# A change to a kernel

A Trainium2 kernel in Tile for eight cores. Each change is traced through the code before it is run; then its result is given, and at the end why.

## The inputs

From the reference program:

~~~python
D_MODEL = 1024
BATCH = 1
SEQ = 512
DEPTH = 1
DIFF_HEADS = 4
DIFF_QK_DIM = 64
DIFF_V_DIM = 2 * DIFF_QK_DIM
DIFF_WIDTH = DIFF_HEADS * DIFF_V_DIM
MOBA_HEADS = 8
MOBA_HEAD_DIM = 64
MOBA_WIDTH = MOBA_HEADS * MOBA_HEAD_DIM
MOBA_BLOCK = 256
MOBA_TOPK = 3
MOBA_Q_CHUNK = 16
MIX_WIDTH = DIFF_WIDTH + MOBA_WIDTH
IN_WIDTH = 4 * DIFF_WIDTH + 4 * MOBA_WIDTH
N_BUCKETS = 32
MAX_DISTANCE = 128
N_BIAS_HEADS = DIFF_HEADS + MOBA_HEADS
Q_BLOCK = 128
NORM_EPS = 1e-6
SUBLN_EPS = 1e-5
NEG = -1e30
kernel_name = "hymba_diff_moba_hybrid"
_drawn_inputs = setup_float32
def setup_float32(seed: int = 0) -> dict:
    key = jax.random.key(0)
    ks = jax.random.split(key, 8)
    x = jax.random.normal(ks[0], (BATCH, SEQ, D_MODEL), jnp.float32)
    norm_pre_g = 1.0 + 0.02 * jax.random.normal(ks[1], (DEPTH, D_MODEL), jnp.float32)
    w_in = jax.random.normal(ks[2], (DEPTH, D_MODEL, IN_WIDTH), jnp.float32) * D_MODEL ** -0.5
    diff_lambda = 0.1 * jax.random.normal(ks[3], (DEPTH, 4, DIFF_QK_DIM), jnp.float32)
    diff_subln_g = 1.0 + 0.02 * jax.random.normal(ks[4], (DEPTH, DIFF_V_DIM), jnp.float32)
    w_out = jax.random.normal(ks[5], (DEPTH, MIX_WIDTH, D_MODEL), jnp.float32) * MIX_WIDTH ** -0.5
    norm_post_g = 1.0 + 0.02 * jax.random.normal(ks[6], (DEPTH, D_MODEL), jnp.float32)
    rel_bias = 0.2 * jax.random.normal(ks[7], (N_BUCKETS, N_BIAS_HEADS), jnp.float32)
    return {"x": x, "norm_pre_g": norm_pre_g, "w_in": w_in, "diff_lambda": diff_lambda,
            "diff_subln_g": diff_subln_g, "w_out": w_out, "norm_post_g": norm_post_g,
            "rel_bias": rel_bias}
def setup_float32(seed=0):
    import zlib
    import numpy as np
    out = dict(_drawn_inputs(seed))
    spreads = {}
    factors = {'diff_lambda': 8.0, 'diff_subln_g': 4.119, 'norm_post_g': 3.88}
    for name, (base, spread) in spreads.items():
        noise = np.random.default_rng([zlib.crc32(name.encode()), seed]).standard_normal(out[name].shape)
        drawn = base * np.exp(spread * noise) if base else spread * noise
        out[name] = __import__('jax').numpy.asarray(drawn.astype(out[name].dtype))
    for name, factor in factors.items():
        out[name] = (out[name] * factor).astype(out[name].dtype)
    return out
def setup_inputs():
    return {k: jnp.asarray(v).astype(jnp.bfloat16) for k, v in setup_float32(0).items()}
~~~

## The kernel

This version passes the check below.

~~~python
import math
import numpy as np
from concourse import bass, mybir
F32 = mybir.dt.float32
BF16 = mybir.dt.bfloat16
ALU = mybir.AluOpType
ACT = mybir.ActivationFunctionType
GROUPS = [list(range(8))]
NEG = -1.0e30
N_BUCKETS, MAX_DISTANCE = 32, 128
def input_shard_spec():
    return {"w_in": (None, None, "core_a")}
def _bucket(n):
    n = np.maximum(n, 0)
    exact = N_BUCKETS // 2
    nf = np.maximum(n, 1).astype(np.float32)
    large = exact + (
        np.log(nf / np.float32(exact), dtype=np.float32)
        / np.float32(math.log(MAX_DISTANCE / exact))
        * np.float32(N_BUCKETS - exact)
    ).astype(np.int32)
    return np.where(n < exact, n, np.minimum(large, N_BUCKETS - 1))
def _bias_table():
    dist = np.arange(255, -128, -1)
    t = np.zeros((33, 383), np.float32)
    ok = dist >= 0
    t[_bucket(dist)[ok], np.nonzero(ok)[0]] += 1.0
    t[31, ok] -= 1.0
    t[32, ~ok] = 1.0
    return t
def _role_table():
    t = np.zeros((8, 27), np.float32)
    for r in range(8):
        diff = r < 4
        t[r, :3] = [-0.5, 1.0, 0.0] if diff else [0.0, 0.0, 1.0]
        for c in range(2):
            t[r, 3 + 12 * c + (r if diff else 2 * r - 4 + c)] = 1.0
    return t
def kernel(tc, ins, outs):
    with (
        tc.sbuf_pool(name="const", bufs=1) as cp,
        tc.sbuf_pool(name="work", bufs=2) as wp,
        tc.psum_pool(name="psA", bufs=4) as psA,
        tc.psum_pool(name="psP", bufs=2) as psP,
        tc.psum_pool(name="psO", bufs=2) as psO,
        tc.manual_schedule(),
    ):
        hT = [cp.tile([128, 2, 4, 8, 32], BF16, name=f"hT{c}") for c in range(2)]
        oT = [cp.tile([128, 8, 32], BF16, name=f"oT{c}") for c in range(2)]
        gat = [cp.tile([128, 8, 256], BF16, name=f"gat{c}") for c in range(2)]
        with tc.collective(
            replica_groups=GROUPS, shared_outs=[t[:] for t in hT + oT + gat], sems=8
        ) as cc:
            _body(tc, ins, outs[0], cp, wp, psA, psP, psO, cc, hT, oT, gat)
def _body(tc, ins, out, cp, wp, psA, psP, psO, cc, hT, oT, gat):
    nc = tc.nc
    x, w_in, w_out = ins["x"], ins["w_in"], ins["w_out"]
    bias_tab = nc.inline_tensor(_bias_table(), name="bias_tab")
    role_tab = nc.inline_tensor(_role_table(), name="role_tab")
    LAM0 = 0.8 - 0.6 * math.exp(0.0)
    AX = mybir.AxisListType.X
    def const(value, name, dtype=F32, shape=(128, 1)):
        t = cp.tile(list(shape), dtype, name=name)
        nc.vector.memset(t[:], value)
        return t
    xt = cp.tile([128, 2, 256], BF16, name="xt")
    w = cp.tile([128, 8, 4, 128], BF16, name="w")
    wo = cp.tile([128, 8, 1024], BF16, name="wo")
    w_view = w_in[0].rearrange("(n p h) (i c) -> p n (h i) c", n=4, h=2, i=4)
    def load_w(eng, col, n):
        eng.dma_start(
            out=w[:, 2 * n : 2 * n + 2].rearrange("p h i c -> p (h i) c"),
            in_=w_view[:, n, :, bass.ds(col, 128)],
        )
    pid_s = nc.sync.partition_id()
    pid_a = nc.scalar.partition_id()
    x_view = x[0].rearrange("(c r) (n f) -> n r c f", c=2, n=4)
    row0 = nc.sync.snap(pid_s * 32)
    for c in range(2):
        nc.sync.dma_start(out=xt[:, c, :], in_=x_view[:, bass.ds(row0, 32), c, :])
    col_a = nc.scalar.snap((pid_a % 4) * 128)
    load_w(nc.scalar, col_a, 0)
    g_pre = cp.tile([128, 8], BF16, name="g_pre")
    nc.sync.dma_start(
        out=g_pre[:].rearrange("p (n h) -> p n h", h=2),
        in_=ins["norm_pre_g"][0].rearrange("(n p h) -> p n h", n=4, h=2),
        allow_slow_non_contiguous=True,
    )
    col_s = nc.sync.snap((pid_s % 4) * 128)
    load_w(nc.sync, col_s, 1)
    role = cp.tile([128, 27], F32, name="role")
    nc.sync.dma_start(out=role[:], in_=role_tab[bass.ds(pid_s, 1), :].broadcast_to([128, 27]))
    relb = cp.tile([32, 12], BF16, name="relb")
    nc.sync.dma_start(out=relb[:], in_=ins["rel_bias"][:, :])
    btab = cp.tile([33, 383], F32, name="btab")
    nc.sync.dma_start(out=btab[:], in_=bias_tab[:])
    load_w(nc.sync, col_s, 2)
    load_w(nc.sync, col_s, 3)
    lamp = cp.tile([128, 4, 64], BF16, name="lamp")
    nc.sync.dma_start(out=lamp[:], in_=ins["diff_lambda"][0:1].broadcast_to([128, 4, 64]))
    subg = cp.tile([128, 1], BF16, name="subg")
    nc.sync.dma_start(
        out=subg[:], in_=ins["diff_subln_g"][0:1, :].rearrange("o p -> p o"),
        allow_slow_non_contiguous=True,
    )
    gpost = cp.tile([128, 256], BF16, name="gpost")
    for n in range(4):
        nc.sync.dma_start(
            out=gpost[32 * n : 32 * n + 32, :],
            in_=ins["norm_post_g"][0:1, 256 * n : 256 * n + 256].broadcast_to([32, 256]),
        )
    ones = const(1.0, "ones", BF16, (128, 128))
    one = const(1.0, "one")
    nc.scalar.preload_act_table_set("natural_log_exp_and_others")
    ident = cp.tile([128, 128], BF16, name="ident")
    nc.gpsimd.affine_select(
        out=ident[:], in_=ones[:], pattern=[[-1, 128]], compare_op=ALU.is_equal,
        fill=0.0, base=0, channel_multiplier=1,
    )
    junkw = const(0.0, "junkw", BF16, (128, 512))
    eps6 = const(1e-6, "eps6")
    eps5 = const(1e-5, "eps5")
    mean = const(1.0 / 128.0, "mean", BF16, (128, 128))
    relb16 = cp.tile([33, 2], BF16, name="relb16")
    nc.vector.memset(relb16[32:33, :], NEG)
    qz = [cp.tile([128, 2, 256], BF16, name=f"qz{c}") for c in range(2)]
    for c in range(2):
        nc.vector.memset(qz[c][64:128, 0, :], 0.0)
        nc.vector.memset(qz[c][0:64, 1, :], 0.0)
    id32 = cp.tile([128, 32], F32, name="id32")
    nc.vector.tensor_reduce(
        out=id32[:], in_=ident[:].rearrange("p (n a) -> p a n", n=4), axis=AX, op=ALU.add
    )
    comb = cp.tile([128, 4, 32], BF16, name="comb")
    nc.vector.tensor_scalar(
        out=comb[:], in0=id32[:].unsqueeze(1).broadcast_to([128, 4, 32]),
        scalar1=1.0 / 1024.0, scalar2=None, op0=ALU.mult,
    )
    comb2 = comb[:].rearrange("p n a -> p (n a)")
    def heat(k):
        for _ in range(k):
            hw = psO.tile([128, 512], F32, name="o")
            nc.tensor.matmul(hw[:], lhsT=ones[:], rhs=junkw[:], start=True, stop=True)
    def power(name, ss, eps, expo):
        t = wp.tile(list(ss.shape), F32, name=name + "_t")
        nc.scalar.activation(t[:], ss, ACT.Ln, bias=eps[:])
        r = wp.tile(list(ss.shape), F32, name=name + "_r")
        nc.scalar.activation(r[:], t[:], ACT.Exp, scale=expo)
        return r
    heat(7)
    ssx = wp.tile([128, 2], BF16, name="ssx")
    junk = wp.tile([128, 2, 256], F32, name="xj")
    with nc.allow_low_precision(reason="partial sums of squares feed a bf16 matmul"):
        nc.scalar.activation(junk[:, 0, :], xt[:, 0, :], ACT.Square, accum_out=ssx[:, 0:1])
        nc.vector.tensor_tensor_reduce(
            out=junk[:, 1, :], in0=xt[:, 1, :], in1=xt[:, 1, :], scale=1.0, scalar=0.0,
            op0=ALU.mult, op1=ALU.add, accum_out=ssx[:, 1:2],
        )
    sx = psA.tile([128, 2], F32, name="bank")
    nc.tensor.matmul(sx[:], lhsT=comb2, rhs=ssx[:], start=True, stop=True)
    heat(1)
    rx = power("rx", sx[:], eps6, -0.5)
    hs = [cp.tile([128, 2, 4, 32], BF16, name=f"hs{c}") for c in range(2)]
    tps = []
    for c in range(2):
        dx = wp.tile([128, 128], BF16, name="dx")
        nc.vector.tensor_scalar(
            out=dx[:], in0=ident[:], scalar1=rx[:, c : c + 1], scalar2=None, op0=ALU.mult
        )
        tp = psP.tile([128, 2, 128], F32, name="pt")
        tps.append(tp)
        for hh in range(2):
            nc.tensor.matmul(
                tp[:, hh, :], lhsT=xt[:, c, hh::2], rhs=dx[:],
                start=(hh == 0), stop=True, skip_group_check=True,
            )
    for c in range(2):
        nc.vector.tensor_tensor(
            out=hs[c][:], in0=tps[c][:].rearrange("p h (n a) -> p h n a", n=4),
            in1=g_pre[:].rearrange("p (n h) -> p h n", h=2).unsqueeze(3).broadcast_to([128, 2, 4, 32]),
            op=ALU.mult,
        )
        dst = hT[c][:].rearrange("p h n r a -> p (h n) r a")
        inc = cc.remote_dma_broadcast_einops(
            dst, hs[c][:].rearrange("p h n a -> p (h n) a"),
            remote_sem=cc.sems[c], repeat="R p f a -> S p f R a",
        )
        cc.wait_inc(cc.sems[c], inc, acquire=[dst])
    pick = wp.tile([32, 2, 12], F32, name="pick")
    nc.vector.tensor_tensor(
        out=pick[:], in0=relb[:].unsqueeze(1).broadcast_to([32, 2, 12]),
        in1=role[0:32, 3:27].rearrange("p (c h) -> p c h", c=2), op=ALU.mult,
    )
    with nc.allow_low_precision(reason="one of the twelve terms is nonzero"):
        nc.vector.tensor_reduce(out=relb16[0:32, :], in_=pick[:], axis=AX, op=ALU.add)
    btab16 = cp.tile([33, 383], BF16, name="btab16")
    nc.scalar.copy(btab16[:], btab[:])
    vp = psA.tile([2, 383], F32, name="bank")
    nc.tensor.matmul(vp[:], lhsT=relb16[:], rhs=btab16[:], start=True, stop=True)
    vec = cp.tile([2, 383], BF16, name="vec")
    nc.scalar.copy(vec[:], vp[:])
    bS = cp.tile([128, 2, 256], BF16, name="bS")
    for c in range(2):
        src = vec[c : c + 1, 127:128]
        nc.scalar.dma_start(
            out=bS[:, c, :], in_=bass.AP(src.tensor, src.offset, [src.ap[0], [-1, 128], [1, 256]])
        )
    heat(7)
    expo, flag, nflag = (role[:, k : k + 1] for k in range(3))
    lprod = cp.tile([128, 2, 64], F32, name="lprod")
    nc.gpsimd.tensor_tensor(out=lprod[:], in0=lamp[:, 0::2, :], in1=lamp[:, 1::2, :], op=ALU.mult)
    lsum = cp.tile([128, 2], F32, name="lsum")
    nc.vector.tensor_reduce(out=lsum[:], in_=lprod[:], axis=AX, op=ALU.add)
    lexp = cp.tile([128, 2], F32, name="lexp")
    nc.scalar.activation(lexp[:], lsum[:], ACT.Exp)
    ml = cp.tile([128, 1], F32, name="ml")
    nc.gpsimd.tensor_tensor(out=ml[:], in0=lexp[:, 1:2], in1=lexp[:, 0:1], op=ALU.subtract)
    nc.gpsimd.tensor_scalar(
        out=ml[:], in0=ml[:], scalar1=-LAM0, scalar2=flag, op0=ALU.add, op1=ALU.mult
    )
    nc.gpsimd.tensor_tensor(out=ml[:], in0=ml[:], in1=nflag, op=ALU.add)
    gscale = cp.tile([128, 1], F32, name="gscale")
    nc.gpsimd.tensor_scalar(
        out=gscale[:], in0=subg[:], scalar1=1.0 - LAM0, scalar2=flag, op0=ALU.mult, op1=ALU.mult
    )
    nc.gpsimd.tensor_tensor(out=gscale[:], in0=gscale[:], in1=nflag, op=ALU.add)
    nc.vector.tensor_copy(wo[0:1, :, 0:1], hT[0][0:1, 0, 0, :, 0:1])
    for t in range(8):
        nc.sync.dma_start(out=wo[:, t], in_=w_out[0, 128 * t : 128 * t + 128, :])
    kT = [cp.tile([128, 256], BF16, name=f"kT{c}") for c in range(2)]
    v1 = [cp.tile([128, 2, 2, 128], BF16, name=f"v1{c}") for c in range(2)]
    gate = [cp.tile([128, 256], F32, name=f"gate{c}") for c in range(2)]
    ogT = [cp.tile([128, 256], BF16, name=f"ogT{c}") for c in range(2)]
    fin = [cp.tile([128, 256], BF16, name=f"fin{c}") for c in range(2)]
    st = {}
    def hrow(c, k):
        return hT[c][:, k % 2, k // 2].rearrange("p r a -> p (r a)")
    def proj_qk(c):
        qk = psA.tile([128, 2, 256], F32, name="bank")
        st["qk", c] = qk
        for k in range(8):
            for sec in (1, 0):
                nc.tensor.matmul(
                    qk[:, sec, :], lhsT=w[:, k, sec, :], rhs=hrow(c, k),
                    start=(k == 0 and sec == 1), stop=(k == 7), skip_group_check=True,
                )
    def keep_qk(c):
        qk = st.pop(("qk", c))
        nc.scalar.copy(kT[c][:], qk[:, 1, :])
        nc.scalar.activation(qz[c][0:64, 0, :], qk[0:64, 0, :], ACT.Copy, scale=0.125)
        nc.vector.tensor_scalar(
            out=qz[c][64:128, 1, :], in0=qk[64:128, 0, :], scalar1=0.125, scalar2=None, op0=ALU.mult
        )
    def proj_v(c):
        vg = psA.tile([128, 2, 256], F32, name="bank")
        st["vg", c] = vg
        for k in range(8):
            for b in range(2):
                nc.tensor.matmul(
                    vg[:, 0, 128 * b : 128 * b + 128],
                    lhsT=hrow(c, k)[:, 128 * b : 128 * b + 128], rhs=w[:, k, 2, :],
                    start=(k == 0 and b == 0), stop=(k == 7), skip_group_check=True,
                )
    def keep_v(c):
        v = st["vg", c][:, 0, :].rearrange("p (b h e) -> p b h e", b=2, h=2)
        for m in range(2):
            nc.scalar.activation(
                v1[c][:, :, m, 64 * m : 64 * m + 64], v[:, :, m, :], ACT.Copy
            )
            nc.scalar.activation(
                v1[c][:, :, m, 64 - 64 * m : 128 - 64 * m], v[:, :, 1 - m, :], ACT.Copy, scale=flag
            )
    def proj_g(c):
        vg = st["vg", c]
        for k in range(8):
            nc.tensor.matmul(
                vg[:, 1, :], lhsT=w[:, k, 3, :], rhs=hrow(c, k),
                start=False, stop=(k == 7), skip_group_check=True,
            )
    def keep_g(c):
        z = st.pop(("vg", c))[:, 1, :]
        e = wp.tile([128, 256], F32, name="ge")
        nc.scalar.activation(e[:], z, ACT.Exp, scale=-1.0)
        l = wp.tile([128, 256], F32, name="gl")
        nc.scalar.activation(l[:], e[:], ACT.Ln, bias=one[:])
        sg = wp.tile([128, 256], F32, name="gs")
        nc.scalar.activation(sg[:], l[:], ACT.Exp, scale=-1.0)
        nc.vector.scalar_tensor_tensor(
            out=gate[c][:], in0=z, scalar=gscale[:, 0:1], in1=sg[:], op0=ALU.mult, op1=ALU.mult
        )
    def scores(i):
        n = 128 * (i + 1)
        ch, b0 = i // 2, 128 * (i % 2)
        if i < 2:
            bank = psA.tile([128, 2, n], F32, name="bank")
            s = [bank[:, c, :] for c in range(2)]
        else:
            bank = None
            s = [psA.tile([128, 512], F32, name="bank")[:, 0:n] for c in range(2)]
        st["s", i] = (bank, s)
        for c in range(2):
            for kc in range(ch + 1):
                m = min(256, n - 256 * kc)
                nc.tensor.matmul(
                    s[c][:, 256 * kc : 256 * kc + m], lhsT=qz[ch][:, c, b0 : b0 + 128],
                    rhs=kT[kc][:, 0:m], start=(kc == 0 and (c == 0 or i > 1)), stop=False,
                    skip_group_check=True,
                )
            m = min(256, n)
            nc.tensor.matmul(
                s[c][:, n - m : n], lhsT=ident[:], rhs=bS[:, c, 256 - m : 256], start=False, stop=True,
                skip_group_check=True,
            )
    def soft(i):
        n = 128 * (i + 1)
        bank, s = st.pop(("s", i))
        nm = wp.tile([128, 2], F32, name="nm")
        sums = wp.tile([128, 2], F32, name="sums")
        p = wp.tile([128, 2, 512], BF16, name="p")
        st["p", i] = (p, sums)
        if bank is not None:
            nc.vector.tensor_reduce(out=nm[:], in_=bank[:], axis=AX, op=ALU.max, negate=True)
        for c in range(2):
            if bank is None:
                nc.vector.tensor_reduce(
                    out=nm[:, c : c + 1], in_=s[c], axis=AX, op=ALU.max, negate=True
                )
            nc.scalar.activation(
                p[:, c, 0:n], s[c], ACT.Exp, bias=nm[:, c : c + 1], accum_out=sums[:, c : c + 1]
            )
    def norm(i):
        p, sums = st.pop(("p", i))
        rec = wp.tile([128, 2], F32, name="rec")
        dg = wp.tile([128, 2, 128], BF16, name="dg")
        st["pd", i] = (p, dg)
        for c in range(2):
            nc.vector.reciprocal(rec[:, c : c + 1], sums[:, c : c + 1])
            nc.vector.tensor_scalar(
                out=dg[:, c, :], in0=ident[:], scalar1=rec[:, c : c + 1],
                scalar2=ml[:, 0:1] if c else 1.0, op0=ALU.mult, op1=ALU.mult,
            )
    def turn(i, engines):
        p, dg = st.pop(("pd", i))
        pts = wp.tile([128, 4, 2, 128], BF16, name="pts")
        st["pts", i] = pts
        for j0, eng in zip(range(0, i + 1, 2), engines):
            j1 = min(j0 + 2, i + 1)
            pt = psP.tile([128, 2, 2, 128], F32, name="pt")
            for c in range(2):
                for j in range(j0, j1):
                    nc.tensor.matmul(
                        pt[:, j - j0, c, :], lhsT=p[:, c, 128 * j : 128 * j + 128], rhs=dg[:, c, :],
                        start=(j == j0 and c == 0), stop=True, skip_group_check=True,
                    )
            if eng == "D":
                nc.vector.tensor_copy(pts[:, j0:j1], pt[:, 0 : j1 - j0])
            else:
                nc.scalar.copy(pts[:, j0:j1], pt[:, 0 : j1 - j0])
    def mix(i):
        pts = st.pop(("pts", i))
        o = psO.tile([128, 512], F32, name="o")
        a = o[:, 0:128]
        for j in range(i + 1):
            for c in range(2):
                nc.tensor.matmul(
                    a, lhsT=v1[j // 2][:, j % 2, c, :], rhs=pts[:, j, c, :],
                    start=(j == 0 and c == 0), stop=(j == i and c == 1),
                )
        sq = wp.tile([128, 128], BF16, name="sq")
        nc.scalar.activation(sq[:], a, ACT.Square)
        st["o", i] = (o, sq)
    def rms(i):
        ch, b0 = i // 2, 128 * (i % 2)
        o, sq = st.pop(("o", i))
        nc.tensor.matmul(o[:, 256:384], lhsT=mean[:], rhs=sq[:], start=True, stop=True)
        rs = power("rs", o[:, 256:384], eps5, expo)
        x1 = wp.tile([128, 128], F32, name="x1")
        nc.vector.tensor_tensor(
            out=x1[:], in0=o[:, 0:128], in1=gate[ch][:, b0 : b0 + 128], op=ALU.mult
        )
        st["r", i] = (x1, rs)
    def gated(i):
        ch, b0 = i // 2, 128 * (i % 2)
        x1, rs = st.pop(("r", i))
        nc.vector.tensor_tensor(
            out=ogT[ch][:, b0 : b0 + 128], in0=x1[:], in1=rs[:], op=ALU.mult
        )
    def swap(ph):
        inc = cc.remote_dma_broadcast_einops(
            oT[ph][:], ogT[ph][:], remote_sem=cc.sems[2 + ph], rearrange="R p (S a) -> S p R a",
        )
        cc.wait_inc(cc.sems[2 + ph], inc, acquire=[oT[ph][:]])
    def project_out(ph):
        y = psO.tile([128, 512], F32, name="o")
        st["y", ph] = y
        for r in range(8):
            for n in range(4):
                nc.tensor.matmul(
                    y[32 * n : 32 * n + 32, 0:256], lhsT=oT[ph][:, r, :],
                    rhs=wo[:, r, 256 * n : 256 * n + 256], start=(r == 0), stop=(r == 7),
                    tile_position=(0, 32 * n),
                )
    def close(ph):
        y = st.pop(("y", ph))
        ysq = wp.tile([128, 256], BF16, name="yj")
        ssy = wp.tile([128, 1], BF16, name="ssy")
        with nc.allow_low_precision(reason="partial sums of squares feed a bf16 matmul"):
            nc.scalar.activation(ysq[:], y[:, 0:256], ACT.Square, accum_out=ssy[:])
        yg = wp.tile([128, 256], F32, name="yg")
        nc.vector.tensor_tensor(out=yg[:], in0=y[:, 0:256], in1=gpost[:], op=ALU.mult)
        nc.tensor.matmul(y[:, 256:257], lhsT=comb2, rhs=ssy[:], start=True, stop=True)
        ry = power("ry", y[:, 256:257], eps6, -0.5)
        o_view = out[0].rearrange("(h r a) c -> h a r c", h=2, r=8)
        for half in range(2):
            part = slice(64 * half, 64 * half + 64)
            sem = cc.sems[4 + 2 * ph + half]
            nc.vector.scalar_tensor_tensor(
                out=fin[ph][part], in0=yg[part], scalar=ry[part, 0:1], in1=xt[part, ph, :],
                op0=ALU.mult, op1=ALU.add,
            )
            inc = cc.remote_dma_broadcast_einops(
                gat[ph][part], fin[ph][part], remote_sem=sem, repeat="R p f -> S p R f"
            )
            cc.wait_inc(sem, inc, acquire=[gat[ph][part]])
            for n in (2 * half, 2 * half + 1):
                nc.sync.dma_start(
                    out=o_view[ph, :, :, 256 * n : 256 * n + 256], in_=gat[ph][32 * n : 32 * n + 32]
                )
    proj_qk(0)
    keep_qk(0)
    proj_v(0)
    keep_v(0)
    scores(0)
    soft(0)
    scores(1)
    soft(1)
    norm(0)
    proj_g(0)
    norm(1)
    proj_qk(1)
    keep_g(0)
    turn(0, "D")
    keep_qk(1)
    turn(1, "D")
    proj_v(1)
    keep_v(1)
    mix(0)
    scores(2)
    soft(2)
    mix(1)
    scores(3)
    rms(0)
    rms(1)
    gated(0)
    gated(1)
    swap(0)
    norm(2)
    soft(3)
    proj_g(1)
    turn(2, "DA")
    keep_g(1)
    norm(3)
    turn(3, "DA")
    mix(2)
    rms(2)
    gated(2)
    mix(3)
    rms(3)
    project_out(0)
    gated(3)
    swap(1)
    close(0)
    project_out(1)
    close(1)
~~~

## The check

Each version is built for the chip and then run in the instruction-level simulator with its race detector on. The run must end, and the outputs must be finite and agree with the reference within bounds. A version can fail by a data race, a semaphore race, a deadlock, NaN or inf, wrong values, a read of memory that it has not written, or a refusal by the build. The simulator fills memory that was never written with NaN and refuses most reads of bytes that still belong to an earlier tile. Tile gives a tile its slot at its first write; tiles of one tag take their slots in the order in which the code first writes them, while other ready work may be reordered; a deadlock over slots is found when the kernel is built. The race detector takes semaphore waits and drains, with what follows from them, as order. Queue order serves between TensorE's matmuls and transposes, except in the row-tile case below; on another engine it does not order a compute instruction's write after an earlier compute instruction's read, whatever the distance. It also counts as data races, when nothing orders them, two engines on one PSUM bank and 32-partition quadrant, reads included; two matmuls from different row tiles of one tiling mode into one bank and quadrant; and two Pool instructions in which different Q7 cores both read or both write the same 16 partitions, the cores being counted from each operand's start partition. A wait on an engine's compute instruction covers its earlier compute instructions. Most reads of SBUF or PSUM bytes last written under another tensor's name are refused, padding included.

## Change 1, to the kernel above

~~~diff
--- before.py
+++ after.py
@@ -76,8 +76,9 @@
     pid_a = nc.scalar.partition_id()
     x_view = x[0].rearrange("(c r) (n f) -> n r c f", c=2, n=4)
     row0 = nc.sync.snap(pid_s * 32)
-    for c in range(2):
-        nc.sync.dma_start(out=xt[:, c, :], in_=x_view[:, bass.ds(row0, 32), c, :])
+    nc.sync.dma_start(out=xt[:, 0, :], in_=x_view[:, bass.ds(row0, 32), 0, :])
+    row_a = nc.scalar.snap(pid_a * 32)
+    nc.scalar.dma_start(out=xt[:, 1, :], in_=x_view[:, bass.ds(row_a, 32), 1, :])
     col_a = nc.scalar.snap((pid_a % 4) * 128)
     load_w(nc.scalar, col_a, 0)
     g_pre = cp.tile([128, 8], BF16, name="g_pre")
@@ -95,7 +96,6 @@
     btab = cp.tile([33, 383], F32, name="btab")
     nc.sync.dma_start(out=btab[:], in_=bias_tab[:])
     load_w(nc.sync, col_s, 2)
-    load_w(nc.sync, col_s, 3)
     lamp = cp.tile([128, 4, 64], BF16, name="lamp")
     nc.sync.dma_start(out=lamp[:], in_=ins["diff_lambda"][0:1].broadcast_to([128, 4, 64]))
     subg = cp.tile([128, 1], BF16, name="subg")
@@ -186,6 +186,8 @@
             remote_sem=cc.sems[c], repeat="R p f a -> S p f R a",
         )
         cc.wait_inc(cc.sems[c], inc, acquire=[dst])
+    nc.vector.tensor_copy(w[0:1, 6:8, 0, 0:1], hs[0][0:1, :, 0, 0:1])
+    load_w(nc.sync, col_s, 3)
     pick = wp.tile([32, 2, 12], F32, name="pick")
     nc.vector.tensor_tensor(
         out=pick[:], in0=relb[:].unsqueeze(1).broadcast_to([32, 2, 12]),
@@ -235,10 +237,11 @@
     st = {}
     def hrow(c, k):
         return hT[c][:, k % 2, k // 2].rearrange("p r a -> p (r a)")
-    def proj_qk(c):
-        qk = psA.tile([128, 2, 256], F32, name="bank")
-        st["qk", c] = qk
-        for k in range(8):
+    def proj_qk(c, ks=range(8)):
+        if 0 in ks:
+            st["qk", c] = psA.tile([128, 2, 256], F32, name="bank")
+        qk = st["qk", c]
+        for k in ks:
             for sec in (1, 0):
                 nc.tensor.matmul(
                     qk[:, sec, :], lhsT=w[:, k, sec, :], rhs=hrow(c, k),
@@ -251,10 +254,11 @@
         nc.vector.tensor_scalar(
             out=qz[c][64:128, 1, :], in0=qk[64:128, 0, :], scalar1=0.125, scalar2=None, op0=ALU.mult
         )
-    def proj_v(c):
-        vg = psA.tile([128, 2, 256], F32, name="bank")
-        st["vg", c] = vg
-        for k in range(8):
+    def proj_v(c, ks=range(8)):
+        if 0 in ks:
+            st["vg", c] = psA.tile([128, 2, 256], F32, name="bank")
+        vg = st["vg", c]
+        for k in ks:
             for b in range(2):
                 nc.tensor.matmul(
                     vg[:, 0, 128 * b : 128 * b + 128],
@@ -263,16 +267,15 @@
                 )
     def keep_v(c):
         v = st["vg", c][:, 0, :].rearrange("p (b h e) -> p b h e", b=2, h=2)
-        for m in range(2):
-            nc.scalar.activation(
-                v1[c][:, :, m, 64 * m : 64 * m + 64], v[:, :, m, :], ACT.Copy
-            )
-            nc.scalar.activation(
-                v1[c][:, :, m, 64 - 64 * m : 128 - 64 * m], v[:, :, 1 - m, :], ACT.Copy, scale=flag
-            )
-    def proj_g(c):
+        nc.scalar.activation(v1[c][:, :, 0, 0:64], v[:, :, 0, :], ACT.Copy)
+        nc.scalar.activation(v1[c][:, :, 0, 64:128], v[:, :, 1, :], ACT.Copy, scale=flag)
+        nc.vector.tensor_scalar(
+            out=v1[c][:, :, 1, 0:64], in0=v[:, :, 0, :], scalar1=flag, scalar2=None, op0=ALU.mult
+        )
+        nc.vector.tensor_copy(v1[c][:, :, 1, 64:128], v[:, :, 1, :])
+    def proj_g(c, ks=range(8)):
         vg = st["vg", c]
-        for k in range(8):
+        for k in ks:
             nc.tensor.matmul(
                 vg[:, 1, :], lhsT=w[:, k, 3, :], rhs=hrow(c, k),
                 start=False, stop=(k == 7), skip_group_check=True,
@@ -285,6 +288,9 @@
         nc.scalar.activation(l[:], e[:], ACT.Ln, bias=one[:])
         sg = wp.tile([128, 256], F32, name="gs")
         nc.scalar.activation(sg[:], l[:], ACT.Exp, scale=-1.0)
+        st["zg", c] = (z, sg)
+    def gates(c):
+        z, sg = st.pop(("zg", c))
         nc.vector.scalar_tensor_tensor(
             out=gate[c][:], in0=z, scalar=gscale[:, 0:1], in1=sg[:], op0=ALU.mult, op1=ALU.mult
         )
@@ -391,7 +397,7 @@
         )
         cc.wait_inc(cc.sems[2 + ph], inc, acquire=[oT[ph][:]])
     def project_out(ph):
-        y = psO.tile([128, 512], F32, name="o")
+        y = psA.tile([128, 512], F32, name="bank")
         st["y", ph] = y
         for r in range(8):
             for n in range(4):
@@ -411,13 +417,12 @@
         nc.tensor.matmul(y[:, 256:257], lhsT=comb2, rhs=ssy[:], start=True, stop=True)
         ry = power("ry", y[:, 256:257], eps6, -0.5)
         o_view = out[0].rearrange("(h r a) c -> h a r c", h=2, r=8)
+        nc.vector.scalar_tensor_tensor(
+            out=fin[ph][:], in0=yg[:], scalar=ry[:, 0:1], in1=xt[:, ph, :], op0=ALU.mult, op1=ALU.add
+        )
         for half in range(2):
             part = slice(64 * half, 64 * half + 64)
             sem = cc.sems[4 + 2 * ph + half]
-            nc.vector.scalar_tensor_tensor(
-                out=fin[ph][part], in0=yg[part], scalar=ry[part, 0:1], in1=xt[part, ph, :],
-                op0=ALU.mult, op1=ALU.add,
-            )
             inc = cc.remote_dma_broadcast_einops(
                 gat[ph][part], fin[ph][part], remote_sem=sem, repeat="R p f -> S p R f"
             )
@@ -426,49 +431,55 @@
                 nc.sync.dma_start(
                     out=o_view[ph, :, :, 256 * n : 256 * n + 256], in_=gat[ph][32 * n : 32 * n + 32]
                 )
-    proj_qk(0)
+    early, late = range(6), range(6, 8)
+    proj_qk(0, early)
+    proj_v(0, early)
+    proj_g(0, early)
+    proj_qk(0, late)
     keep_qk(0)
-    proj_v(0)
+    proj_v(0, late)
+    proj_g(0, late)
     keep_v(0)
     scores(0)
     soft(0)
     scores(1)
     soft(1)
+    proj_qk(1)
     norm(0)
-    proj_g(0)
     norm(1)
-    proj_qk(1)
+    turn(0, "D")
+    turn(1, "D")
     keep_g(0)
-    turn(0, "D")
     keep_qk(1)
-    turn(1, "D")
     proj_v(1)
     keep_v(1)
-    mix(0)
     scores(2)
     soft(2)
+    mix(0)
     mix(1)
+    gates(0)
     scores(3)
     rms(0)
     rms(1)
+    norm(2)
     gated(0)
     gated(1)
     swap(0)
-    norm(2)
     soft(3)
     proj_g(1)
     turn(2, "DA")
+    mix(2)
     keep_g(1)
     norm(3)
+    project_out(0)
     turn(3, "DA")
-    mix(2)
+    gates(1)
+    mix(3)
     rms(2)
+    close(0)
+    rms(3)
     gated(2)
-    mix(3)
-    rms(3)
-    project_out(0)
     gated(3)
     swap(1)
-    close(0)
     project_out(1)
     close(1)
~~~

### Trace

1. The diff in order.
   - x load: half 1 of `xt` moves to the scalar queue with a new `row_a`.
   - `load_w(nc.sync, col_s, 3)` moves behind the hT broadcasts, after a one-partition DVE write into `w[0:1, 6:8, 0, 0:1]`.
   - `proj_qk`, `proj_v`, `proj_g` take a range `ks`; a tile is made only if `0 in ks`.
   - `keep_v`: two of four copies move from ACT to DVE.
   - `keep_g` splits: `gates(c)` now holds the last read of `z`.
   - `project_out`: `y` moves from tag "o" (psO) to tag "bank" (psA, 4 slots).
   - `close`: one full `fin` write replaces two halves.
   - The closing call list is reordered.

2. x load. `row_a = nc.scalar.snap(pid_a * 32)` has the same value as `row0`, from the scalar engine's own partition id. The slice `x_view[:, bass.ds(row_a, 32), 1, :]` is [4, 32, 256] into [128, 256], as for half 0. The destination columns are disjoint, so the two queues need no mutual order. The ACT square reads half 0 and the DVE reduce reads half 1, each behind its own DMA. Closed.

3. Marker and late weight load. Is the operand legal, and is the DMA ordered? `w[0:1, 6:8, 0, 0:1]` is [1, 2, 1]; `hs[0][0:1, :, 0, 0:1]` is [1, 2, 1], both bf16 at partition 0. `hs[0]` is fully written by the earlier `tensor_tensor`; the remote send only reads it, so this adds a read beside a read. `load_w(3)` covers `w[:, 6:8]`, hence the marker bytes: a write after a write that Tile orders with a wait, after which the DMA replaces the marker.
   Can SP stall for ever? The marker needs `hs`, which needs `xt`, `g_pre` and DVE constants. All their DMAs stand earlier on SP or ACT. `role`, `relb`, `btab`, `lamp`, `subg` and `gpost` also precede it. No cycle. Matmuls with k=6,7 read these bytes after the DMA; k=0..5 touch slices 0 to 5 only.

4. Split accumulation. `vg0`: first `proj_v` k=0, b=0 has start=True and clears the bank's bits over four quadrants. b=1 and then k=1..5 overwrite or add. `proj_g(0, early)` k=0 has start=False on columns 256 to 511, whose bits are still clear, so it overwrites; k=1..5 add. `proj_qk(0, late)` works in another bank. `proj_v(0, late)` and `proj_g(0, late)` have no start and add on set bits, as the Trainium skill's PSUM page states for `has_written`. For `qk0`, start is only at k=0, sec=1; sec 0 overwrites clear bits. The late call finds the tile in `st` because the pop comes in `keep_qk`. Sums are complete at k=7 before any keep. Correct.

5. `keep_v` on two engines. Old m=1: columns 64:128 get head 1 unscaled, columns 0:64 get head 0 times flag. The new DVE lines do exactly that; all 128 columns of both m are written for both b. `flag` is an fp32 [128, 1] operand, the one tensor input is PSUM, and the output is SBUF bf16: legal. Do ACT and DVE collide on the `vg` bank? Both read one tile, and Tile serializes two engines on one bank of one tensor, reads included. Closed by that tracker.

6. Tag "bank", four slots, by lifetime. `sx` and `vp` end before the projections. `qk0`, `vg0`, `s0`, `s1` follow; `keep_qk(0)` frees `qk0` before `scores(0)`. `qk1` takes a slot among the three freed by `sx`, `vp`, `qk0`. `vg0` now lives until `gates(0)`, after `soft(2)`. At `proj_v(1)`: `s0`, `s1` end at `soft`, `qk1` at `keep_qk(1)`, so only `vg0` is held. `vg1` takes one, and `scores(2)` takes the last two. Full: `vg0`, `vg1`, two of s2. `scores(3)` needs two: `soft(2)` frees two and `gates(0)` a third, all coded before it and needing nothing after it.
   Would fixed rotation make `vg1` wait on `vg0`? In the old code, counting by rotation, the second s3 tile would have waited on `vg1`, released only after `proj_g(1)`, later on the same TensorE queue; that version builds, so slots come from whatever is free. `y0` comes when only `vg1` still has to be read and `soft(3)` is earlier. `y1` needs one of `y0`, `vg1`, s3; closed.

7. Other tags. psO: o0 and o1 open in `mix(0)`, `mix(1)` and close in `rms(0)`, `rms(1)`; o2 and o3 likewise, two slots. `pts`: `turn(2)` and `turn(3)` come after `mix(0)` and `mix(1)`. `p` and `dg`: index 2 after `turn(0)`, 3 after `turn(1)`. `sums` 2 and 3 follow `norm(0)` and `norm(1)`. `x1` and `rs_r`: at most two open between `rms(2)` and `gated(3)`. `gs`: two tiles in all. pt: each one made in a `turn` is evacuated within that `turn`.

8. Values in the new order. `gates(0)` precedes `rms(0)`, which reads `gate[0]`; `gates(1)` precedes `rms(2)`. `keep_v(1)` precedes `mix(2)`; `keep_qk(1)` precedes `scores(2)`. `proj_g(1)` still follows `proj_v(1)`'s start. `gates(1)` reads `z` after `keep_g(1)` stored it. Nothing is read before its writer.

9. `project_out` in psA: [128, 512] fp32 is one 2 KiB bank. Four column tiles write separate quadrants, each with its own start at r=0. Column 256 is written by the `comb2` matmul before `power` reads it; no unwritten column is read.

10. `close` and the collectives. `fin` full write: `yg`, `ry` [128, 1] and `xt` match; both half sends follow it. Semaphores 4 to 7 keep one send each. `close(0)` now sends before `swap(1)`. Can the cores block? `close(0)` needs `project_out(0)`, which needs every core's `swap(0)`, and that precedes any dependence on it. All cores run the same order. Then `swap(1)` needs only local `gated(2)` and `gated(3)`. No ring of waits. `oT` and `gat` are each written once by peers.

11. Weighing. The riskiest new access is the long-held `vg0` bank across `proj_v(1)` and `scores(2)`, where all four slots are full; `soft(2)` and `gates(0)`, coded before `scores(3)`, close it. The second is ACT and DVE on one `vg` bank, closed by bank tracking. No fault is left; a pass is expected.

Verdict before the run: it passes the check (chance of passing: 88 in 100).

### Result

The version passed the check.

## Why change 1 passed

A near version deadlocked:

~~~text
concourse.bass_interp.DeadlockException: Deadlock detected!
Tile o_576 (needed by I-577, InstMatmult from kernel.py::371) is waiting for a slot of tag 'o' (without tag= or offset=, a tile's tag is its name) of pool 'psO' (bufs=2); all of that tag's slots are held by o_508, o_529.
If the tiles on a line above must be live at the same time, raise bufs= for their tag or give some of them another tag.
Core 0, ins I-578, InstMatmult from kernel.py::371 deadlocked waiting for instruction I-577, InstMatmult from kernel.py::371 to start in instruction I-578
[cut]
~~~

From that version to this one:

~~~diff
--- before.py
+++ after.py
@@ -398,5 +398,5 @@
         cc.wait_inc(cc.sems[2 + ph], inc, acquire=[oT[ph][:]])
     def project_out(ph):
-        y = psO.tile([128, 512], F32, name="o")
+        y = psA.tile([128, 512], F32, name="bank")
         st["y", ph] = y
         for r in range(8):
~~~

The change could most easily have broken in the slots of tag "o", which has two. The new order opens `mix(2)`, `project_out(0)` and `mix(3)` before `rms(2)`. Each `mix` writes a tile of tag "o", and that tile stays live until its `rms` has read it.

In the near version `project_out` also took its tile there, with `y = psO.tile([128, 512], F32, name="o")`. Then `o_508` and `o_529` held both slots while `o_576` waited. The message puts the waiting matmul at line 371, which by the line numbers of the diffs is the matmul in `mix`. By the order of the calls the waiter is then the tile of `mix(3)`, and the holders are the tiles of `mix(2)` and `project_out(0)`. The `mix(2)` tile is released only after `rms(2)`, whose matmul stands behind `mix(3)` on TensorE. The `project_out(0)` tile is released only in `close(0)`, which is later still. So the wait could not end. The build finds this, and nothing reaches a chip.

Here `y = psA.tile([128, 512], F32, name="bank")` leaves "o" with two tiles for two slots. The pool psA has room: at `project_out(0)` only `vg` of chunk 1 has a read coded later, and `soft(3)` has already been issued for the score tiles.

In the earlier kernel the tag was "o" too, but `rms(2)` and `rms(3)` preceded `project_out(0)`.

The rule, from the message: a tile waits until a slot of its tag is free.

The trace in hindsight. Step 7 decided the case: it counts the `mix` tiles o2 and o3 as the two tiles of psO, which is true only because `y` has left that tag, as step 1 records. Step 6 supplies the other half, the room in "bank": `vg0`, `vg1` and two tiles of `scores(2)` fill four slots, and `soft(2)` with `gates(0)` frees three before `scores(3)`. That recount agrees with the code. The trace did not say that keeping `y` in psO would deadlock under the new order; the near run shows it. The pass settles for the checker the doubts over rotation in step 6, the two engines on one bank in step 5 and the marker write in step 3.

To carry over. When calls are reordered so that a `project_out` falls between two `mix` calls and their `rms`, count the live tiles of each PSUM tag at that point against its bufs. If one is too many, see whether its release stands behind the waiting matmul on TensorE.
